# A change to a kernel

A Trainium2 kernel in raw Bass. Each change is traced through the code before it is run; then its result is given, and at the end why.

## The inputs

From the reference program:

~~~python
D_MODEL = 1024
BATCH = 1
SEQ = 256
DEPTH = 2
CHUNK = 64
HEAD_DIM = 64
D_POOL = D_MODEL // 4
POOL_WINDOWS = (2, 4, 8, 16)
N_POOL_GROUPS = len(POOL_WINDOWS)
POOL_GROUP = D_POOL // N_POOL_GROUPS
D_CHUNK = 3 * D_MODEL // 8
N_CHUNK_HEADS = D_CHUNK // HEAD_DIM
LEFT_CHUNKS = 8
BAND = (LEFT_CHUNKS + 1) * CHUNK
REL_CLIP = 128
D_SB = D_MODEL - D_POOL - D_CHUNK
N_SB_HEADS = D_SB // HEAD_DIM
SB_BLOCK = 128
D_IN = D_POOL + 3 * D_CHUNK + 3 * D_SB
D_FF = ((8 * D_MODEL // 3 + 127) // 128) * 128
N_EXPERTS = 8
TOP_K = 2
D_FF_EXPERT = D_FF
N_DENSE = (DEPTH + 1) // 2
N_MOE = DEPTH // 2
ALPHA = (2.0 * DEPTH) ** 0.25
BETA = (8.0 * DEPTH) ** -0.25
LN_EPS = 1e-5
RMS_EPS = 1e-6
NEG_INF = -1e30
DEPTH_2 = 4
N_MIXERS = 3
ROT_DIM = HEAD_DIM // 4
ROPE_THETA = 500000.0
NORM_EPS = 1e-6
D_FF_2 = 4 * D_MODEL
DIFF_HEADS = D_MODEL // (2 * HEAD_DIM)
DIFF_QK_WIDTH = DIFF_HEADS * 2 * HEAD_DIM
DIFF_V_DIM = 2 * HEAD_DIM
DENSE_Q_BLOCK = 128
MOBA_BLOCK = 256
def setup_inputs(seed=0):
    out = dict(first_inputs(seed))
    for name, value in second_inputs(seed + 1).items():
        if name != "x":
            out[name + "_2"] = value
    return out
def setup_inputs(seed=0):
    import zlib
    import numpy as np
    out = dict(_drawn_inputs(seed))
    spreads = {}
    factors = {'pool_scale': 3.129,
     'mlp_norm_g_2': 3.296,
     'diff_lam_q2_2': 4.708,
     'diff_subln_g_2': 3.842,
     'swa_b_in_2': 26.092,
     'swa_sinks_2': 18.114,
     'final_norm_g_2': 7.827}
    for name, (base, spread) in spreads.items():
        noise = np.random.default_rng([zlib.crc32(name.encode()), seed]).standard_normal(out[name].shape)
        drawn = base * np.exp(spread * noise) if base else spread * noise
        out[name] = __import__('jax').numpy.asarray(drawn.astype(out[name].dtype))
    for name, factor in factors.items():
        out[name] = (out[name] * factor).astype(out[name].dtype)
    return out
~~~

## The kernel

This version passes the check below. Parts that the changes do not touch are left out, as marked.

~~~python
import math
from contextlib import ExitStack
import concourse.bass as bass
from concourse import mybir
F32 = mybir.dt.float32
F32R = mybir.dt.float32r
I32 = mybir.dt.int32
U32 = mybir.dt.uint32
ALU = mybir.AluOpType
ACT = mybir.ActivationFunctionType
AX = mybir.AxisListType
P = 128
S, D = 256, 1024
NT = S // P
KT = D // P
HD = 64
# ... lines 17 to 21 left out
LN_EPS, RMS_EPS, NORM_EPS = 1e-5, 1e-6, 1e-6
# ... lines 23 to 25 left out
HYB, DIFF, MOBA, SWA = range(4)
KIND = [HYB, HYB, DIFF, MOBA, SWA, DIFF]
NL = len(KIND)
NSOFT = {HYB: 6, DIFF: 16, MOBA: 16, SWA: 16}
NSTICK = {HYB: 6, DIFF: 0, MOBA: 0, SWA: 0}
VW = {HYB: 64, DIFF: 128, MOBA: 64, SWA: 64}
OGRP = {HYB: 3, DIFF: 2, MOBA: 4, SWA: 4}
DIFF_INDEX = {2: 0, 5: 3}
LAMBDA_INIT = {l: 0.8 - 0.6 * math.exp(-0.3 * i) for l, i in DIFF_INDEX.items()}
DIFF_SLOT = {2: 0, 5: 1}
CHUNKS = {HYB: [(1280, 512), (1792, 512), (0, 512), (512, 512), (2304, 256), (1024, 256)],
          DIFF: [(0, 512), (1024, 512), (512, 512), (1536, 512), (2048, 512), (2560, 512)],
          MOBA: [(0, 512), (1024, 512), (512, 512), (1536, 512), (2048, 512), (2560, 512)],
          SWA: [(1024, 256), (0, 512), (512, 512)]}
LATE = {HYB: 2, DIFF: 2, MOBA: 2, SWA: 1}
ROPES = {DIFF: [[(0, 8), (16, 8)], [(8, 8), (24, 8)]], MOBA: [[(0, 8), (16, 8)], [(8, 8), (24, 8)]],
         SWA: [[(16, 2)], [(0, 8)]], HYB: []}
WIDTHS = {HYB: [512] * 5 + [256], DIFF: [512] * 8, MOBA: [512] * 8, SWA: [512] * 8}
# ... lines 44 to 53 left out
NAT = {HYB: 1, DIFF: 2, MOBA: 2, SWA: 2}
GRP0 = before([0 if l == 1 else len(WIDTHS[KIND[l]]) - NAT[KIND[l]] for l in range(NL)])
STEP0 = before([0 if l == 1 else 4 for l in range(NL)])
NORMED0 = before([{HYB: 6, DIFF: 8}.get(k, 0) for k in KIND])
NAT0 = before([0 if l == 1 else 2 * NAT[KIND[l]] for l in range(NL)])
ROOTS = [w for l in range(NL) for w in (
    [4, 2, 1, 1, 1, 1] if KIND[l] == HYB else [1, 1] + [2] * (8 * (KIND[l] == DIFF)) + [1, 1])] + [1, 1]
def proj_at(l, c, t):
    return EV0[l] + (2 * t + c if c < 2 else 2 * c + t) + 1
class Plan:
    def __init__(self):
# ... lines 65 to 68 left out
        for l in range(NL):
            k = KIND[l]
            self.proj.append([self.take(w // 256, ("proj_done", proj_at(l, c, 1)))
                              for c, (_, w) in enumerate(CHUNKS[k])])
            self.out.append(self.take(4))
# ... lines 74 to 85 left out
            else:
                ws = WIDTHS[k]
                s0 = STEP0[l]
                for g in range(len(ws) + 1):
                    if g < len(ws):
                        done = g0 + g - NAT[k] + 1
                        if k == HYB:
                            gate[g] = self.take(ws[g] // 256, ("gate_done", done) if g else ("step_done", s0 + 3))
                            up[g] = self.take(ws[g] // 256, ("up_done", done) if g else ("step_done", s0 + 4))
                        else:
                            up[g] = self.take(ws[g] // 256, ("up_done", done) if g >= 2 else ("step_done", s0 + 3 + g))
                    if g:
                        down[g - 1] = self.take(ws[g - 1] // 256)
            self.gate.append(gate)
            self.up.append(up)
            self.down.append(down)
    def take(self, n, last=None):
        out = []
        for i in range(n):
            slot = self.n % NR
            if last is not None and i == n - 1:
                self.freed.append(last)
            else:
                self.used[slot] += 1
                self.freed.append(("used", self.used[slot]))
            out.append(self.n)
# ... lines 112 to 129 left out
def build(nc, A, out, bias_scratch):
    with ExitStack() as ctx:
# ... lines 132 to 147 left out
        subg = sb("subg", [P, 2, 2 * HD])
# ... lines 149 to 158 left out
        rstd = sb("rstd", [P, 8, 16])
# ... lines 160 to 164 left out
        sq = sb("sq", [P, NT, 8])
# ... lines 166 to 241 left out
        names = ["swa_bias", "sinks", "pool_scale", "pool_w", "lam", "subg", "rel", "pos", "router", "pool_m",
# ... lines 243 to 251 left out
        var_ready, root_ready = sem("var_ready"), sem("root_ready")
# ... lines 253 to 262 left out
        pool_read, normed = sem("pool_read"), sem("parts_normed")
# ... lines 264 to 295 left out
        def gather_at(i, place):
            return {(1, 2): 0, (2, 1): 1, (2, 2): 2, (3, 0): 3, (3, 1): 4, (3, 2): 5, (4, 0): 6, (4, 1): 7}.get((i, place))
# ... lines 298 to 336 left out
        def late_used(l, i):
            n = late_parts(l)
            last = {HYB: (5, 6), SWA: (3, 6)}.get(KIND[l], (1, 5))
# ... lines 340 to 347 left out
        def stick_mask(at):
            return cst[:, at:at + 384].rearrange("p c -> p () c").broadcast_to([P, 2, 384])
# ... lines 350 to 360 left out
        def head_cols(l, j):
# ... lines 362 to 364 left out
            if k == DIFF:
# ... lines 366 to 377 left out
        def rotate(engine, link, parts, tmp_at):
            at, todo = 0, []
            for h0, n in parts:
# ... lines 381 to 386 left out
                for i, (a, c) in enumerate(((x1, 0), (x2, 1), (x2, 0), (x1, 1))):
                    table = cos_sin[:, c].rearrange("p t c -> p t () c").broadcast_to([P, NT, n, 8])
                    ins = engine.tensor_tensor(tmp[i], a, table, ALU.mult)
                todo.append((x1, x2, tmp))
# ... lines 391 to 397 left out
        def _(sp):
# ... lines 399 to 416 left out
            gains = [A["g_mix"][0], A["ln1_g"][0], A["ln1_b"][0], A["ln2_g"][0], A["ln2_b"][0],
                     A["g_mix"][1], A["ln1_g"][1], A["ln1_b"][1], A["ln2_g"][1], A["ln2_b"][1]]
            for l in range(4):
                gains += [A["attn_norm_g_2"][l], A["mlp_norm_g_2"][l]]
            gains.append(A["final_norm_g_2"])
            next_gain = [0]
            def load_gains(n):
                for _ in range(n):
# ... lines 425 to 427 left out
                    sp.dma_start(gain[u % 3][:], gains[u].partition_broadcast(P)).then_inc(gain_loaded[u % 3], 16)
                    next_gain[0] += 1
            def small():
# ... lines 431 to 436 left out
                sp.dma_start(subg[:], A["diff_subln_g_2"].partition_broadcast(P)).then_inc(got["subg"], 16)
# ... lines 438 to 461 left out
            def load_experts():
# ... lines 463 to 467 left out
                for g in range(n + 2):
                    if g < n:
                        gate(g)
                        if g == 0:
                            sp.wait_ge(normed, NORMED0[2])
# ... lines 473 to 479 left out
            for l in range(NL):
                for c, (col, width) in enumerate(CHUNKS[KIND[l]]):
                    load_cols(PLAN.proj[l][c], w_in[l], col, width)
                    if l == 0 and c == 0:
                        load_x(1)
                    if l == 0 and c == 1:
                        load_pool_m()
                        sp.dma_start(pool_w[:], A["pool_w"].rearrange("l g c d -> c l g d")).then_inc(
                            got["pool_w"], 16)
                    if l == 0 and c == 2:
                        sp.dma_start(cst[:, P:], A["cst"][:, P:]).then_inc(cst_loaded, 16)
                        small()
                    if c == (2 if KIND[l] == SWA else 3):
                        if l == 1:
                            load_toeplitz(1)
                        load_gains(3 if KIND[l] == HYB else 1)
                        if l == 2:
                            sp.wait_ge(normed, NORMED0[2])
                            sp.dma_start(swa_bias, A["swa_b_in_2"][0].partition_broadcast(P)).then_inc(
                                got["swa_bias"], 16)
                if l == 0:
                    sp.wait_ge(rel_done, 2)
                    sp.dma_start(bias_scratch, rel_rev[:]).then_inc(rel_stored, 16)
                    sp.wait_ge(rel_stored, 16)
                    load_toeplitz(0)
                for n in range(4):
                    load_rows(PLAN.out[l][n:n + 1], w_out[l], mixed_block(l, n) * 256)
                if l == 1:
                    load_experts()
                else:
                    load_dense(l)
            for t in range(NT):
                sp.wait_ge(y_done, t + 1)
                sp.dma_start(out[0, t * P:(t + 1) * P, :], y[:, t]).then_inc(stored, 16)
            sp.wait_ge(stored, 16 * NT)
        @block.gpsimd
        def _(pool):
            pool.wait_ge(cst_loaded, 16)
            done = [0]
            def roots(n):
                for _ in range(n):
                    r = done[0]
                    w = ROOTS[r]
                    pool.wait_ge(var_ready, r + 1)
                    pool.tensor_tensor(rstd[:, r % 8, 0:w], var[:, r % 8, 0:w], cst[:, C_HALF:C_HALF + w],
                                       ALU.pow).then_inc(root_ready, 1)
                    done[0] += 1
            def stick_masks(l):
                for p in range(NSTICK[KIND[l]] // 2):
                    pool.wait_ge(z_read, HEAD0[l] + 2 * p + 2)
                    if p < 2:
                        pool.wait_ge(qk_turned, HEAD0[l] // 2 + 3)
# ... lines 532 to 537 stand in the diff
                ins.then_inc(pchain, 1)
                pool.wait_ge(pchain, chain[0])
            for l in range(NL):
                if KIND[l] != HYB:
                    roots(2)
                if KIND[l] == SWA:
                    pool.wait_ge(rope_sin, 1)
# ... lines 545 to 551 stand in the diff
            pe.wait_ge(ident_loaded, 16)
            def turn(q, t):
                if q == 0:
                    pe.wait_ge(x_loaded[t], 16)
                else:
                    pe.wait_ge(nat_ready, 2 * (2 * (q // 3) - (q % 3 == 0)) + t + 1)
                for kq in range(2):
                    for k in range(4):
                        mm = pe.transpose(bank[2 * t + kq][:, k * P:(k + 1) * P],
                                          source(q)[:, t, (4 * kq + k) * P:(4 * kq + k + 1) * P], ident)
                    mm.then_inc(turned, 1)
            def turn_mixed(l, s):
                if KIND[l] in (MOBA, SWA):
                    pe.wait_ge(o_read, OG0[l] + (2, 2, 3, 4)[s])
                else:
                    pe.wait_ge(normed, NORMED0[l] + ((4, 4, 6, 6) if KIND[l] == HYB else (4, 4, 6, 8))[s])
                for i in range(4):
                    if s < 2 and KIND[l] != HYB:
                        t, k = s, i
                    else:
                        t, k = i // 2, 2 * mixed_block(l, s) + i % 2
                    mm = pe.transpose(bank[(2, 3, 0, 1)[s]][:, i * P:(i + 1) * P], y[:, t, k * P:(k + 1) * P], ident)
                mm.then_inc(turned, 1)
            def split_ready(u, half):
                pe.wait_ge(lo_ready[u % NR], u // NR * 2 + half + 1)
            def pool_means(l):
                pe.wait_ge(got["pool_m"], 16)
                pe.wait_ge(proj_ev, proj_at(l, 2, 1))
                pe.wait_ge(z_read, HEAD0[l] + NSTICK[HYB])
                for gp in range(2):
                    for g in range(2):
                        c = (2 * gp + g) * HD
                        for t in range(NT):
                            mm = pe.matmul(bank[gp][0:HD, g * S:(g + 1) * S], h_mix[:, t, c:c + HD],
                                           pool_m[:, t, 2 * gp + g, :], start=(t == 0), stop=(t == NT - 1))
                    mm.then_inc(pool_done, 1)
            def pool_map(l):
                pe.wait_ge(got["pool_w"], 16)
                pe.wait_ge(pool_copied, 2 * l + 2)
                for t in range(NT):
                    for g in range(4):
                        mm = pe.matmul(bank[1][:, t * D_POOL + g * HD:t * D_POOL + (g + 1) * HD],
                                       pool_t[:, g, t * P:(t + 1) * P], pool_w[:, l, g, :], start=True, stop=True)
                mm.then_inc(pool_out, 1)
            def project_part(l, c, j, t):
                units, width = PLAN.proj[l][c], CHUNKS[KIND[l]][c][1]
                u, k1 = units[j], 2048 // width
                hi, lo = as_k(whi[u % NH], k1), as_k(wlo[u % NR], k1)
                for k in range(k1):
                    if t == 0 and k % (k1 // 2) == 0:
                        split_ready(u, k // (k1 // 2))
                    kx = j * k1 + k
# ... lines 604 to 729 left out
            def rise(units, b, done):
                n = len(units)
                k1 = KT // n
                for j, u in enumerate(units):
# ... lines 734 to 743 left out
                    mm.then_inc(used[u % NR] if j < n - 1 else done, 1)
# ... lines 745 to 828 left out
            def keep_on(b, n):
                for _ in range(n):
                    pe.matmul(bank[b][:, :].rearrange("p (a c) -> p a c", a=4), minus[:, :],
                              minus[:, :].rearrange("p c -> p () c").broadcast_to([P, 4, P]), start=True, stop=True)
# ... lines 833 to 1016 left out
            def moe():
# ... lines 1018 to 1030 left out
                for g in range(8):
# ... lines 1032 to 1034 left out
                    counts.append(tokens_of(g))
# ... lines 1036 to 1053 left out
            def soft_heads(l):
                kind = KIND[l]
                n, dv, og, late = NSOFT[kind], VW[kind], OGRP[kind], late_parts(l)
                for i in range(n + 4):
# ... lines 1058 to 1116 left out
                    if 0 <= j < n:
                        s = SOFT0[l] + j
                        if j == 0:
                            pe.wait_ge(proj_ev, EV0[l] + {HYB: 12, SWA: 2}.get(kind, 10))
# ... lines 1121 to 1176 left out
        def _(act):
            chain = [0]
            def link(ins):
                chain[0] += 1
                ins.then_inc(achain, 1)
                act.wait_ge(achain, chain[0])
# ... lines 1183 to 1235 left out
            def sticks(l):
                third, fourth = PLAN.proj[l][2:4]
                def magnitudes(p):
# ... lines 1239 to 1241 left out
                    act.activation(stick_e(p), stick_e(p), ACT.Exp, scale=-1.0).then_inc(achain, 1)
# ... lines 1243 to 1281 left out
            def soft_heads(l):
                kind = KIND[l]
                n = NSOFT[kind]
                for i in range(max(n + (3 if kind == DIFF else 2), late_parts(l) + 6)):
# ... lines 1286 to 1302 left out
                    if 0 <= j < n and kind == DIFF:
# ... lines 1304 to 1323 left out
            def dense(l):
# ... lines 1325 to 1345 left out
                for g in range(NAT[k], n):
                    gate, up = PLAN.gate[l].get(g, []), PLAN.up[l][g]
                    fn, done, b = (ACT.Silu, gate_done, 0) if k == HYB else (ACT.Relu, up_done, 2 * (g % 2))
                    after(gate if k == HYB else up[:-1])
                    act.wait_ge(done, hb + g + 1)
# ... lines 1351 to 1466 left out
            def square():
                squares[0] += 1
                act.wait_ge(x_summed, squares[0])
                act.activation(y[:, 1], x[:, 1], ACT.Square, accum_out=sq[:, 1, 0:1]).then_inc(squared, 1)
# ... lines 1471 to 1483 left out
                if l == 1:
                    for t in range(NT):
                        ins = act.activation(xn_hi[:, t], x[:, t], ACT.Copy)
                    ins.then_inc(xn_hi_ready, 1)
                    act.wait_ge(gap, 1)
                    act.activation(topf[:, :, 4:5], topf[:, :, 3:4], ACT.Exp).then_inc(gap_exp, 1)
                    moe()
                    turn(6, 0)
                    hi(PLAN.proj[2][0][0] - 1 + NH)
                    square()
                    turn(6, 1)
                else:
                    dense(l)
                    norms(last_units(l), 3 * l + 3, l >= 1)
        @block.vector
        def _(dve):
            chain = [0]
            asked = [0]
            gains_at = [0]
            def link(ins):
                chain[0] += 1
                ins.then_inc(dchain, 1)
                dve.wait_ge(dchain, chain[0])
            def lo(u, halves=None):
                if u >= NU:
                    return
                if halves is None:
                    dve.wait_ge(hi_ready[u % NR], u // NR * 2 + 2)
                    dve.tensor_tensor(wlo[u % NR][:, :], raw[u % NR][:, :], whi[u % NH][:, :].bitcast(F32),
                                      ALU.subtract).then_inc(lo_ready[u % NR], 2)
                else:
                    for half in halves:
                        h = slice(half * 1024, (half + 1) * 1024)
                        dve.wait_ge(hi_ready[u % NR], u // NR * 2 + half + 1)
                        dve.tensor_tensor(wlo[u % NR][:, h], raw[u % NR][:, h], whi[u % NH][:, h].bitcast(F32),
                                          ALU.subtract).then_inc(lo_ready[u % NR], 1)
            def after(units):
                for u in units:
                    lo(u + NH)
            def turn(q, t):
                for kq in range(2):
                    n = 2 * t + kq
                    dve.wait_ge(t_hi, 4 * q + n + 1)
                    dve.tensor_tensor(xt_lo[:, 4 * kq:4 * kq + 4, t * P:(t + 1) * P],
                                      bank[n][:, :].rearrange("p (k s) -> p k s", k=4),
                                      xt_hi[:, 4 * kq:4 * kq + 4, t * P:(t + 1) * P].bitcast(F32),
                                      ALU.subtract).then_inc(t_lo, 1)
            def turn_mixed(l, s):
                dve.wait_ge(t_hi, 4 * (3 * l + 1) + s + 1)
                dve.tensor_tensor(mixed_cols(xt_lo, l, s), mixed_bank(l, s), mixed_cols(xt_hi, l, s).bitcast(F32),
                                  ALU.subtract).then_inc(t_lo, 1)
# ... lines 1535 to 1540 stand in the diff
                dve.wait_ge(root_ready, r + 1)
                return rstd[:, r % 8]
            def next_gain():
                u = gains_at[0]
                gains_at[0] += 1
                dve.wait_ge(gain_loaded[u % 3], 16 * (u // 3 + 1))
                return gain[u % 3]
            def acc_ready(acc, t):
                if t == 0:
                    dve.wait_ge(acc_done, acc + 1 - (acc > 3))
                else:
                    wait_used(dve, LAST_UNIT[acc])
            nat = [0]
            def gain_done(n):
                for _ in range(n):
                    dve.engine_nop().then_inc(gain_used, 1)
            def all_natural(n):
                nat[0] += 2
                dve.wait_ge(nat_ready, nat[0])
                gain_done(n)
            def layer_norm_sums(acc, t):
                if acc != 3:
                    acc_ready(acc, t)
                    for half in range(2):
                        c = slice(half * 512, (half + 1) * 512)
                        ins = dve.scalar_tensor_tensor(out=x[:, t, c], in0=x[:, t, c], scalar=ALPHA,
                                                       in1=bank[4 + 2 * t + half][:, :], op0=ALU.mult, op1=ALU.add)
                    link(ins)
                for half in range(2):
                    ins = dve.bn_stats(stats[:, t, half], x[:, t, half * 512:(half + 1) * 512])
                link(ins)
                link(dve.bn_aggr(mv[:, t], stats[:, t]))
                return ask_root(mv[:, t, 1:2], 1.0, LN_EPS, 1)
            def layer_norm_end(asked_root, t, g, b):
                link(dve.scalar_tensor_tensor(out=x[:, t], in0=x[:, t], scalar=mv[:, t, 0:1], in1=g[:],
                                              op0=ALU.subtract, op1=ALU.mult))
                r = root(asked_root)
                return dve.scalar_tensor_tensor(out=x[:, t], in0=x[:, t], scalar=r[:, 0:1], in1=b[:],
                                                op0=ALU.mult, op1=ALU.add)
            def add(acc, t):
                acc_ready(acc, t)
                for half in range(2):
                    c = slice(half * 512, (half + 1) * 512)
                    ins = dve.tensor_tensor(x[:, t, c], x[:, t, c], bank[4 + 2 * t + half][:, :], ALU.add)
                return ins
            def rms_sum():
                link(dve.tensor_tensor_reduce(y[:, 0], x[:, 0], x[:, 0], 1.0, 0.0, ALU.mult, ALU.add, sq[:, 0, 0:1]))
                return ask_root(sq[:, 0, 0:1], 1.0 / D, NORM_EPS, 1)
            def rms_sum_of_second():
                dve.wait_ge(squared, squares[0])
                return ask_root(sq[:, 1, 0:1], 1.0 / D, NORM_EPS, 1)
            def rms_end(asked_root, t, g, done):
                r = root(asked_root)
                dve.scalar_tensor_tensor(out=y[:, t], in0=x[:, t], scalar=r[:, 0:1], in1=g[:], op0=ALU.mult,
                                         op1=ALU.mult).then_inc(done, 1)
            def norms(units, acc, q, rms):
                final = q == 3 * NL
                g = next_gain()
                if rms:
                    done = y_done if final else nat_ready
                    link(add(acc, 0))
                    rms_end(rms_sum(), 0, g, done)
# ... lines 1603 to 1613 left out
                if rms:
# ... lines 1615 to 1617 left out
                    rms_end(rms_sum_of_second(), 1, g, done)
# ... lines 1619 to 1651 left out
            def reverse_rel():
                dve.wait_ge(got["rel"], 16)
                dve.tensor_copy(rel_rev[:, 127:REVW], rel_in[:, REL - 1::-1]).then_inc(rel_done, 1)
                dve.tensor_copy(rel_rev[:, 0:127], rel_in[:, REL - 1:REL].broadcast_to([12, 127])).then_inc(rel_done, 1)
            def setup():
# ... lines 1657 to 1683 left out
                for l, d in DIFF_SLOT.items():
                    link(dve.tensor_tensor(lam[:, 8 + d:9 + d], lam[:, 6 + d:7 + d], lam[:, 4 + d:5 + d], ALU.subtract))
                    link(dve.tensor_scalar(lam[:, 10 + d:11 + d], lam[:, 8 + d:9 + d], -LAMBDA_INIT[l], None, ALU.add))
                dve.wait_ge(got["subg"], 16)
                for l, d in DIFF_SLOT.items():
                    link(dve.tensor_scalar(subg[:, d], subg[:, d], 1.0 - LAMBDA_INIT[l], None, ALU.mult))
# ... lines 1690 to 1695 left out
            def project(l):
                for c in range(2):
                    add_bias(l, c, 0)
                for c in range(2 if KIND[l] == HYB else first_late(l)):
# ... lines 1700 to 1702 left out
                        add_bias(l, c, t)
                    if KIND[l] == SWA:
                        turn_pairs(l, c, EV0[l] + 3 + c)
                    after(units[-1:])
                    if l == 0 and c == 1:
                        reverse_rel()
                    if KIND[l] in (DIFF, MOBA) and c % 2 == 1:
                        turn_pairs(l, c // 2, EV0[l] + 2 * c + 2)
            def turn_pairs(l, part, evacuated):
                if l == 2 and part == 0:
                    dve.wait_ge(rope_sin, 1)
                dve.wait_ge(proj_ev, evacuated)
                ins = rotate(dve, link, ROPES[KIND[l]][part], rope_tmp[:, part])
                if KIND[l] == SWA and part == 0:
                    link(ins)
                    keys = h_qkv[:, :, D:D + 2 * HD].rearrange("p t (g c) -> p t g c", c=HD)
                    twice = h_qkv[:, :, TWICE:TWICE + 4 * HD].rearrange("p t (g i c) -> p t g i c", g=2, i=2)
                    for i in range(2):
                        ins = dve.tensor_copy(twice[:, :, :, i], keys)
                ins.then_inc(rope_done, 1)
            def finish_group(l, order, soft):
                kind = KIND[l]
                og, dv = OGRP[kind], VW[kind]
                if order % og != og - 1:
                    return
                gi = order // og
                o = OG0[l] + gi
                b = bank[6 + o % 2]
                j0 = order - og + 1
                dve.wait_ge(pv_done, HEAD0[l] + order + 1)
                src = b[:, 0:NT * og * dv].rearrange("p (t h c) -> p t h c", t=NT, c=dv)
                if not soft:
                    at = D_POOL + D_CHUNK + j0 * HD
                    link(dve.tensor_copy(y[:, :, at:at + og * HD].rearrange("p t (h c) -> p t h c", c=HD), src))
                else:
                    j0 -= NSTICK[kind]
                    j = slice(j0, j0 + og)
                    if kind == SWA:
                        link(dve.tensor_tensor(sums[:, :, j], sums[:, :, j], esink[:, :, j], ALU.add))
                    link(dve.reciprocal(rinv[:, :, j], sums[:, :, j]))
                    if kind == DIFF:
                        d = DIFF_SLOT[l]
                        link(dve.tensor_scalar(rinv[:, :, j0 + 1:j0 + 2], rinv[:, :, j0 + 1:j0 + 2],
                                               lam[:, 10 + d:11 + d], None, ALU.mult))
                    r = rinv[:, :, j].rearrange("p t h -> p t h ()").broadcast_to([P, NT, og, dv])
                    if kind == DIFF:
                        link(dve.tensor_tensor(o_tmp[:], src, r, ALU.mult))
                        h = j0 // 2
                        link(dve.tensor_tensor(y[:, :, h * P:(h + 1) * P], o_tmp[:, :, 0], o_tmp[:, :, 1], ALU.add))
                        for t in range(NT):
                            ins = dve.tensor_tensor_reduce(o_tmp[:, t, 0], y[:, t, h * P:(h + 1) * P],
# ... lines 1754 to 1762 stand in the diff
                                               ALU.mult))
                dve.engine_nop().then_inc(o_read, 1)
            def soft_heads(l):
                kind = KIND[l]
                n = NSOFT[kind]
                mask = cst[:, {HYB: C_CHUNK, SWA: C_WINDOW}.get(kind, C_CAUSAL):][:, 0:384]
                if kind == SWA:
                    dve.wait_ge(got["sinks"], 16)
                if kind == HYB:
                    early_gain = next_gain()
                for i in range(n + 4):
                    if i == 3 and kind == HYB:
                        finish_group(l, 2, False)
                    if i == 4 and kind == HYB:
                        finish_group(l, 5, False)
                    j = i - 1
                    if 0 <= j < n:
                        g, s = HEAD0[l] + NSTICK[kind] + j, SOFT0[l] + j
                        dve.wait_ge(scored, g + 1)
                        if s >= 4:
                            dve.wait_ge(pt_done, s - 3)
                        for t, c in enumerate((slice(0, P), slice(P, 3 * P))):
                            ins = dve.tensor_tensor_reduce(z[:, s % 4, c], bank[g % 2][:, c], mask[:, c], SCALE, -3e38,
                                                           ALU.add, ALU.max, mx[:, t, j:j + 1])
                        ins.then_inc(z_read, 1)
                        dve.wait_ge(z_read, g + 1)
                        if kind == SWA:
                            dve.tensor_scalar(nmx[:, :, j], mx[:, :, j], sinks[:, j:j + 1], -1.0, ALU.max,
                                              ALU.mult).then_inc(nmx_ready, 1)
                        else:
                            dve.tensor_scalar(nmx[:, :, j], mx[:, :, j], -1.0, None, ALU.mult).then_inc(nmx_ready, 1)
                    if i < late_parts(l):
                        for u, half in late_used(l, i):
                            lo(u + NH, (half,))
                    j = i - 3
                    if 0 <= j < n and kind != DIFF:
                        s = SOFT0[l] + j
                        dve.wait_ge(pt_done, s + 1)
                        dve.tensor_copy(pt[:, s % 4], pt_bank(l, j)[:, 0:384]).then_inc(pt_ready, 1)
                    if i >= late_parts(l):
                        for u, half in late_used(l, i):
                            lo(u + NH, (half,))
                    if i == 4 and kind == HYB:
                        asked_early = early_sums(l)
                    if i == 5 and kind == HYB:
                        early_norms(early_gain, asked_early)
                    if i == n + 1 + (kind == HYB):
                        for s in range(2):
                            turn_mixed(l, s)
                    j = i - 4
                    if 0 <= j < n:
# ... lines 1814 to 1820 left out
            def sticks(l):
# ... lines 1822 to 1831 left out
                                                  op0=ALU.max, op1=ALU.add))
                    dve.tensor_tensor(stick_e(p), stick_e(p), stick_mask(C_STRICT), ALU.mult).then_inc(sp_ready, 1)
                take_scores(0)
                after(third[:1])
                take_scores(1)
                take_scores(2)
                if l == 0:
                    dve.wait_ge(cst_loaded, 16)
                for p in range(3):
                    softplus(p)
                after(third[1:])
                dve.wait_ge(got["pool_scale"], 16)
                dve.wait_ge(pool_out, l + 1)
                dve.tensor_tensor(y[:, :, 0:D_POOL], bank[1][:, :].rearrange("p (t c) -> p t c", t=NT),
                                  pool_scale[:, l].rearrange("p c -> p () c").broadcast_to([P, NT, D_POOL]),
                                  ALU.mult).then_inc(pool_read, 1)
                dve.wait_ge(pool_read, l + 1)
                after(fourth[:1])
                stick_arguments(l, 0)
                stick_arguments(l, 1)
                after(fourth[1:])
                stick_arguments(l, 2)
            def stick_arguments(l, p):
                dve.wait_ge(zm_ready, STICK0[l] // 2 + p + 1)
                for h in range(2):
                    dve.wait_ge(c_done, STICK0[l] + 2 * p + h + 1)
                    dve.tensor_tensor(stick_a(p)[:, h], stick_a(p)[:, h], bank[4 + h][:, 0:384],
                                      ALU.subtract).then_inc(arg_ready, 1)
            def early_sums(l):
                for t in range(NT):
                    for i, (at, w) in enumerate(PARTS[0:2]):
                        to = i * STICKS
                        ins = dve.tensor_tensor_reduce(h_mix[:, t, to:to + w], y[:, t, at:at + w], y[:, t, at:at + w],
                                                       1.0 / w, 0.0, ALU.mult, ALU.add, part_sq[:, t, i:i + 1])
                link(ins)
                return ask_root(part_sq[:].rearrange("p t c -> p (t c)"), 1.0, RMS_EPS, 4)
            def scale_part(g, t, at, w, r):
                dve.scalar_tensor_tensor(out=y[:, t, at:at + w], in0=y[:, t, at:at + w], scalar=r, in1=g[:, at:at + w],
                                         op0=ALU.mult, op1=ALU.mult).then_inc(normed, 1)
            def early_norms(g, asked_root):
                r = root(asked_root)
                for t in range(NT):
                    for i, (at, w) in enumerate(PARTS[0:2]):
                        scale_part(g, t, at, w, r[:, 2 * t + i:2 * t + i + 1])
            def late_norm(l, g):
                at, w = PARTS[2]
                for t in range(NT):
                    ins = dve.tensor_tensor_reduce(h_mix[:, t, at:at + w], y[:, t, at:at + w], y[:, t, at:at + w],
                                                   1.0 / w, 0.0, ALU.mult, ALU.add, sq[:, t, 2:3])
                link(ins)
                r = root(ask_root(sq[:, :, 2], 1.0, RMS_EPS, 2))
                for t in range(NT):
# ... lines 1884 to 1897 stand in the diff
                parts = bank[4][:, 0:32].rearrange("p (t h e) -> p t h e", t=NT, h=2)
                link(dve.tensor_copy(gw[:], parts[:, :, 1]))
                link(dve.tensor_tensor(lg[:], parts[:, :, 0], gw[:], ALU.add))
                for t in range(NT):
                    ins = dve.max(top[:, t], lg[:, t])
                link(ins)
                for t in range(NT):
                    ins = dve.max_index(topi[:, t], top[:, t], lg[:, t])
                link(ins)
                dve.tensor_copy(topf[:, :, 0:2], topi[:, :, 0:2])
                dve.tensor_tensor(topf[:, :, 3:4], top[:, :, 1:2], top[:, :, 0:1], ALU.subtract).then_inc(gap, 1)
                dve.wait_ge(gap_exp, 1)
                link(dve.tensor_scalar(topf[:, :, 5:6], topf[:, :, 4:5], 1.0, None, ALU.add))
                link(dve.reciprocal(topf[:, :, 6:7], topf[:, :, 5:6]))
                link(dve.tensor_tensor(topf[:, :, 7:8], topf[:, :, 6:7], topf[:, :, 4:5], ALU.mult))
                for t in range(NT):
                    for i, dst in ((0, gw), (1, lg)):
                        ins = dve.tensor_scalar(dst[:, t], cst[:, C_IOTA:C_IOTA + 8], topf[:, t, i:i + 1],
                                                topf[:, t, 6 + i:7 + i], ALU.is_equal, ALU.mult)
                    for i, dst in ((0, chosen), (1, top)):
                        ins = dve.tensor_scalar(dst[:, t], cst[:, C_IOTA:C_IOTA + 8], topf[:, t, i:i + 1], None,
                                                ALU.is_equal)
                link(ins)
                dve.tensor_tensor(gw[:], gw[:], lg[:], ALU.add)
                dve.tensor_tensor(chosen[:], chosen[:], top[:], ALU.add).then_inc(gates, 1)
                dve.wait_ge(xn_hi_ready, 1)
                dve.tensor_tensor(xn_lo[:], x[:], xn_hi[:].bitcast(F32), ALU.subtract).then_inc(xn_lo_ready, 1)
                dve.wait_ge(ranked, 1)
                dve.tensor_copy(count[:], bank[3][:, 16:24])
                dve.tensor_copy(slot_of[:], bank[3][:, 0:16].rearrange("p (t e) -> p t e", t=NT)).then_inc(counted, 1)
                dve.wait_ge(counted, 1)
            def moe():
                gate, up, down = PLAN.gate[1], PLAN.up[1], PLAN.down[1]
                def place_tokens(e):
                    for t in range(NT):
                        ins = dve.tensor_scalar(perm[:, e % 2, t], iota[:], slot_of[:, t, e:e + 1], chosen[:, t, e:e + 1],
                                                ALU.is_equal, ALU.mult)
                    ins.then_inc(perm_ready, 1)
                def width(g):
                    return WIDTHS[HYB][g % NG]
                def product_b(g):
                    dve.wait_ge(up_b, g + 1)
                    dve.wait_ge(silu_b, g + 1)
                    dve.wait_ge(silu_a, g + 1)
                    if g:
                        dve.wait_ge(turned_b, g)
                    dve.tensor_tensor(e_hf[:, 1, 0:width(g)], e_sg[:, 1, 0:width(g)], bank[0][:, 0:width(g)],
                                      ALU.mult).then_inc(mid_b, 1)
                def product_a(g):
                    dve.wait_ge(up_a, g + 1)
                    dve.wait_ge(silu_a, g + 1)
# ... lines 1949 to 2038 left out
            def dense(l):
# ... lines 2040 to 2049 left out
                    product(l, 1)
                    after(second[1:])
                else:
                    square_of(l, 0)
                    square_of(l, 1)
                    after(first[:1])
                    square_of(l, 2)
                    take_nat(l, 0, 0)
                    after(first[1:])
                    take_nat(l, 0, 1)
                    after(second[:1])
                    square_of(l, 3)
                    after(second[1:])
                    for t in range(NT):
                        take_nat(l, 1, t)
                    after(PLAN.down[l][0])
                for g in range(NAT[k], n):
                    up, w = PLAN.up[l][g], 2 * ws[g]
                    after(PLAN.gate[l].get(g, []))
                    if k == HYB and g == 1:
                        take_nat(l, 0, 1)
                    after(up[:-1])
                    dve.wait_ge(act_done, hb + g + 1)
                    if g > NAT[k]:
                        dve.wait_ge(hl_ready, hb + g)
                    if k == HYB:
                        dve.wait_ge(up_done, hb + g + 1)
                        for i in range(len(up)):
                            c = slice(i * 512, (i + 1) * 512)
                            ins = dve.tensor_tensor(h_f[:, c], sg[:, c], bank[2 + i][:, :], ALU.mult)
                    else:
                        ins = dve.tensor_tensor(h_f[:, 0:w], sg[:, 0:w], sg[:, 0:w], ALU.mult)
                    ins.then_inc(h_mid, 1)
                    if g < n - 1:
                        after(up[-1:])
                    dve.wait_ge(hh_ready, hb + g + 1)
                    dve.tensor_tensor(h_lo[:, g % 2, 0:w], h_f[:, 0:w], h_hi[:, g % 2, 0:w].bitcast(F32),
                                      ALU.subtract).then_inc(hl_ready, 1)
                    after(PLAN.down[l][g - 1] if g < n - 1 else up[-1:])
                    if l == 0 and g == 1:
                        setup()
            for l in range(NL):
                if l == 0:
                    turn(0, 0)
                    for u in range(NH):
                        lo(u, (0, 1))
                    turn(0, 1)
                if KIND[l] == SWA:
                    dve.wait_ge(got["swa_bias"], 16)
                project(l)
                if KIND[l] == HYB:
# ... lines 2101 to 2108 stand in the diff
                        dve.wait_ge(x_loaded[t], 16)
                norms(PLAN.out[l], 2 * l, 3 * l + 2, KIND[l] != HYB)
                if l == 1:
                    gates_of(l)
                    moe()
                    norms_of_experts()
                else:
                    dense(l)
                    norms(last_units(l), 2 * l + 1, 3 * l + 3, l >= 1)
def constants():
    import numpy as np
    f = np.float32
    c = np.zeros((P, C_N), f)
    i = np.arange(P)[:, None]
    j = np.arange(P)[None, :]
    c[:, C_ID:C_ID + P] = i == j
    c[:, C_TRI:C_TRI + P] = i >= j
    c[:, C_ONE:C_ONE + P] = 1
    c[:, C_FLIP:C_FLIP + P] = 8.0 * (i + j == P - 1)
    kt = np.arange(S)[None, :]
    def two_tiles(ok):
        return np.where(np.concatenate([ok(i, kt[:, :P]), ok(i + P, kt)], axis=1), 0.0, NEG).astype(f)
    c[:, C_CAUSAL:C_CAUSAL + 384] = two_tiles(lambda q, k: k <= q)
    c[:, C_CHUNK:C_CHUNK + 384] = two_tiles(lambda q, k: k // 64 <= q // 64)
    c[:, C_WINDOW:C_WINDOW + 384] = two_tiles(lambda q, k: (k <= q) & (q - k < 128))
    strict = np.concatenate([i < kt, (i + P) < kt[:, P:]], axis=1)
    c[:, C_STRICT:C_STRICT + 384] = strict
    c[:, C_STRICTNEG:C_STRICTNEG + 384] = np.where(strict, 0.0, NEG)
    c[:, C_IOTA:C_IOTA + 8] = np.arange(8)
    c[:, C_INV:C_INV + 8] = (f(500000.0) ** (-np.arange(0, 16, 2, dtype=f) / f(16))).astype(f)
    c[:, C_HALF:C_HALF + 16] = -0.5
    c[:, C_ONECOL] = 1
    tq, ts = np.arange(S)[None, :], np.arange(S)[:, None]
    pm = np.zeros((P, NT, 4, S), f)
    for g, w in enumerate((2, 4, 8, 16)):
        m = ((tq >= ts) & (tq - ts < w)) / np.minimum(tq + 1.0, w) - (tq == ts)
        pm[:, :, g, :] = m.astype(f).reshape(NT, P, S).transpose(1, 0, 2)
    iota = np.broadcast_to(np.arange(S, dtype=f), (P, S)).copy()
    return {"cst": c, "pool_m": pm, "iota": iota}
_INS = ["x", "w_in", "pool_w", "pool_scale", "rel_bias", "g_mix", "w_out", "ln1_g", "ln1_b", "ln2_g", "ln2_b",
        "ffn_wg", "ffn_wu", "ffn_wd", "moe_router", "moe_wg", "moe_wu", "moe_wd", "positions_2", "attn_norm_g_2",
        "mlp_norm_g_2", "diff_w_in_2", "diff_w_out_2", "diff_lam_q1_2", "diff_lam_k1_2", "diff_lam_q2_2",
        "diff_lam_k2_2", "diff_subln_g_2", "moba_w_in_2", "moba_w_out_2", "swa_w_in_2", "swa_b_in_2", "swa_sinks_2",
        "swa_w_out_2", "mlp_w_up_2", "mlp_w_down_2", "final_norm_g_2"]
def kernel(**inputs):
    import numpy as np
    import concourse.bacc as bacc
    from concourse.bass_utils import run_bass_kernel_spmd as run
    nc = bacc.Bacc("TRN2", target_bir_lowering=False, num_devices=1)
    arrays = {name: np.ascontiguousarray(inputs[name]) for name in _INS}
    arrays.update(constants())
# ... lines 2160 to 2166 left out
~~~

## The check

Each version is built for the chip and then run in the instruction-level simulator with its race detector on. The run must end, and the outputs must be finite and agree with the reference within bounds. A version can fail by a data race, a semaphore race, a deadlock, NaN or inf, wrong values, a read of memory that it has not written, or a refusal by the build. The simulator fills memory that was never written with NaN and refuses most reads of bytes that still belong to an earlier tile.

## Change 1, to the kernel above

~~~diff
--- before.py
+++ after.py
@@ -532,6 +532,16 @@
                     else:
                         pool.wait_ge(pool_out, l + 1)
                     pool.tensor_tensor(stick_a(p), stick_z(p), stick_mask(C_STRICTNEG), ALU.add).then_inc(zm_ready, 1)
+            def diff_norms(l):
+                for h in range(8):
+                    r = done[0]
+                    roots(1)
+                    pool.wait_ge(root_ready, r + 1)
+                    for t in range(NT):
+                        v = y[:, t, h * P:(h + 1) * P]
+                        ins = pool.scalar_tensor_tensor(out=v, in0=v, scalar=rstd[:, r % 8, t:t + 1],
+                                                        in1=subg[:, DIFF_SLOT[l]], op0=ALU.mult, op1=ALU.mult)
+                    ins.then_inc(normed, 1)
             chain = [0]
             def link(ins):
                 chain[0] += 1
@@ -545,7 +555,9 @@
                     pool.wait_ge(proj_ev, EV0[l + 1])
                     rotate(pool, link, [(8, 8)], late_tmp).then_inc(late_rope_done, 1)
                 stick_masks(l)
-                roots({HYB: 6, DIFF: 10}.get(KIND[l], 2))
+                if KIND[l] == DIFF:
+                    diff_norms(l)
+                roots(6 if KIND[l] == HYB else 2)
             roots(2)
         @block.tensor
         def _(pe):
@@ -1535,6 +1547,8 @@
             def ask_root(src, scale, eps, w):
                 r = asked[0]
                 asked[0] += 1
+                if r >= 8:
+                    dve.wait_ge(root_ready, r - 7)
                 dve.tensor_scalar(var[:, r % 8, 0:w], src, scale, eps, ALU.mult, ALU.add).then_inc(var_ready, 1)
                 return r
             def root(r):
@@ -1754,9 +1768,7 @@
                                                            y[:, t, h * P:(h + 1) * P], 1.0, 0.0, ALU.mult, ALU.add,
                                                            sq[:, t, h:h + 1])
                         link(ins)
-                        head_asks.append(ask_root(sq[:, :, h], 1.0 / P, NORM_EPS, 2))
-                        if h:
-                            norm_head(l, h - 1)
+                        ask_root(sq[:, :, h], 1.0 / P, NORM_EPS, 2)
                     else:
                         at = (D_POOL if kind == HYB else 0) + j0 * HD
                         link(dve.tensor_tensor(y[:, :, at:at + og * dv].rearrange("p t (h c) -> p t h c", c=dv), src, r,
@@ -1884,14 +1896,6 @@
                     scale_part(g, t, at, w, r[:, t:t + 1])
                 dve.wait_ge(normed, NORMED0[l + 1])
                 gain_done(1)
-            def norm_head(l, h):
-                r = root(head_asks.pop(0))
-                for t in range(NT):
-                    v = y[:, t, h * P:(h + 1) * P]
-                    ins = dve.scalar_tensor_tensor(out=v, in0=v, scalar=r[:, t:t + 1], in1=subg[:, DIFF_SLOT[l]],
-                                                   op0=ALU.mult, op1=ALU.mult)
-                ins.then_inc(normed, 1)
-            head_asks = []
             def gates_of(l):
                 after(PLAN.out[1][-2:-1])
                 dve.wait_ge(logits, 1)
@@ -2101,8 +2105,6 @@
                     sticks(l)
                 soft_heads(l)
                 turn_mixed(l, 2)
-                if KIND[l] == DIFF:
-                    norm_head(l, 7)
                 turn_mixed(l, 3)
                 if l == 0:
                     for t in range(NT):
~~~

### Trace

1. The hunks in order.
 - Pool gains `diff_norms(l)`: per head one root, a wait on `root_ready`, two in-place `scalar_tensor_tensor` on `y`, reading `rstd` and `subg`, and one increment of `normed`.
 - Pool's layer loop: DIFF runs `diff_norms` and then `roots(2)`, where it ran `roots(10)`.
 - `ask_root`: for r >= 8 DVE waits `root_ready >= r - 7` before writing `var[:, r % 8]`.
 - `finish_group`: the head's ask stays, and the delayed `norm_head` call goes.
 - `norm_head` and `head_asks` go. With them go DVE's `root(...)` waits for these heads and DVE's DIFF increments of `normed`.
 - The layer loop loses `norm_head(l, 7)` between `turn_mixed(l, 2)` and `turn_mixed(l, 3)`.

2. Root numbering. `ROOTS` gives 6 entries for HYB, 12 for DIFF ([1,1], eight 2s, [1,1]) and 4 for MOBA and SWA, plus 2 at the end. Layer 0 has roots 0-5 and layer 1 has 6-11. Layer 2 starts at 12: `roots(2)` takes 12 and 13, `diff_norms` takes 14-21 and `roots(2)` takes 22 and 23. Layers 3 and 4 take 24-27 and 28-31. Layer 5 takes 32 and 33, heads 34-41, then 42 and 43, and the final pair is 44 and 45. Each DIFF layer still consumes 12. Width `w = 2` for heads matches the ask of `sq[:, :, h]`, two columns.

3. Does Pool read `rstd` too early? In `diff_norms`, `r = done[0]` is taken before `roots(1)`, so for head 0 of layer 2 r = 14 and slot 6. The pow increments `root_ready` to 15, and `pool.wait_ge(root_ready, r + 1)` waits for 15. Pool alone increments it, so 15 means that pow finished. The Trainium skill's GPSIMD page warns that consecutive Pool instructions are no barrier across cores; this wait is the completion wait it asks for, and partitions match besides. Head 7 has r = 21, slot 5, wait 22. All closed.

4. Can Pool overwrite an `rstd` slot still being read? Root 22 lands in slot 6, which head 0's multiply read as root 14. Both are on Pool, the reader is earlier, and Pool's wait `root_ready >= 16` on head 1's pow, issued after that multiply, covers it. For slots that DVE reads, such as root 13 in slot 5, the next writer is root 21, which waits `var_ready >= 22`. DVE's ask 21 follows its read of root 13, through links in `finish_group` that wait for later DVE work. That order stands.

5. Can DVE overwrite `var` before Pool reads it? The old path had head waits that kept asks close to roots; they are gone. Layer 2 head 0 asks r = 14 and now waits `root_ready >= 7`, meaning root 6 finished, the previous reader of slot 6. Head 7, r = 21, waits for 14, meaning root 13. Ask 22 waits for 15, root 14. The first guarded ask, r = 8, waits for 1, root 0. The guard names exactly the previous occupant each time, so no off-by-one remains.

6. Could that guard hang? Ask r waits on root r - 8, whose ask lies eight earlier in DVE's own order. For ask 22 Pool must finish root 14, needing only `var_ready >= 15` and its earlier queue. Between heads Pool waits only for `var_ready` and its own `root_ready`. Layer 2 has no stick masks (`NSTICK` is 0), and the rotate with `rope_sin` belongs to SWA, layer 4. In the HYB layers ask 8 needs root 0, taken in layer 0. No cycle forms.

7. Data in `y` for a head. DVE writes `y[:, :, h * P:(h + 1) * P]` from `o_tmp` inside `link`, then reads it in two `tensor_tensor_reduce`, and `link(ins)` waits before `ask_root`. Pool passes `var_ready >= r + 1` only after that ask, so DVE's write and both reads are over. Later heads touch other columns. For h = 7 the columns are 896-1023, inside D = 1024.

8. Who reads the normalized `y`? PE's `turn_mixed` waits `normed` at NORMED0 + (4, 4, 6, 8). For layer 2, NORMED0 is 12, giving 16, 16, 18 and 20. Stages 0 and 1 transpose k = 0..3, heads 0-3. Heads 0-3 bring 16 in head order. The stage column choice through `mixed_block` has its definition left out, but its waits are unchanged and the head order is unchanged. The increment sits on the t = 1 multiply; Pool cores are FIFO, so its completion on all cores covers t = 0.

9. Does DVE block itself without `norm_head`? At i = n + 1 = 17, `turn_mixed(l, 0)` needs `normed` 16, from heads asked at group orders 1, 3, 5 and 7, all issued earlier. `turn_mixed(l, 2)` and `(l, 3)` follow `soft_heads`, whose last trip i = 19 gives order 15 and head 7. Pool then delivers 20 unaided.

10. Later overwrites of `y`: `rms_sum` writes `y[:, 0]` on DVE after `add`, which waits `acc_done`. PE finishes that accumulation after the transposes gated at 20. ACT's `square` writes `y[:, 1]` after `x_summed`. So Pool's writes precede both through PE.

11. `normed` now has two incrementers. DVE makes 12 in layers 0 and 1, and `late_norm` ends with `dve.wait_ge(normed, NORMED0[l + 1])`. Pool's thirteenth follows `var_ready >= 15`, which follows those on DVE. No HYB layer comes afterwards, so DVE never increments again. SP's `wait_ge(normed, NORMED0[2])` is 12, still met by DVE's twelve; PE's 16-20 and 28-kind thresholds (layer 5 base 20, so 24-28) are Pool's alone. The counts do not mix.

12. `subg` is scaled by DVE in `setup`, called in layer 0, each inside `link`. Pool reads it in layer 2 behind a much later DVE ask. Slot `DIFF_SLOT` is 0 for layer 2 and 1 for layer 5, each 128 wide, matching `v`.

13. Operand legality: all operands are SBUF fp32 with 128 partitions and no PSUM, which Pool cannot touch. The scalar is a [P, 1] column. The Trainium skill does not say that Pool takes or refuses `scalar_tensor_tensor`; no printed line refuses it. Sharing of ports with DVE costs time only.

14. Weighing: the riskiest new access is Pool's in-place write of `y` between DVE's reductions and PE's transposes; `var_ready` closes the front and `normed` the back. The `var` reuse is closed by `dve.wait_ge(root_ready, r - 7)`. The one residue is builder acceptance of the Pool operation. The forecast is that the version passes.

Verdict before the run: it passes the check (chance of passing: 86 in 100).

### Result

The version was refused by the build.

~~~text
ValueError: I-1184: Engine Pool is invalid for TensorScalarPtr instruction. Must be DVE. A scalar_tensor_tensor runs only on the Vector engine (DVE), and the compiler refuses the program. Use nc.vector.scalar_tensor_tensor
  line 2166, in kernel: build(nc, aps, out, scratch)
  line 515, in build: @block.gpsimd
  line 559, in _: diff_norms(l)
  line 542, in diff_norms: ins = pool.scalar_tensor_tensor(out=v, in0=v, scalar=rstd[:, r % 8, t:t + 1],
~~~

## Trying a fix

The message refuses `pool.scalar_tensor_tensor` at line 542, reached through `diff_norms(l)` at line 559: a TensorScalarPtr instruction of this form runs only on DVE. Change 1 set this off by moving the old `norm_head` product to Pool with its operation unchanged. Step 13 left acceptance open and step 14 called it the one residue. The repair has to compute `(v * rstd) * subg` on Pool with an accepted operation. Pool's printed code already builds `tensor_tensor`, with `ALU.pow` and with broadcast operands. Two products can replace the refused one, but the second reads what the first wrote, so `link` must wait between them. Moving the call to DVE would undo the change. No other printed Pool line uses `scalar_tensor_tensor`.

~~~diff
--- before.py
+++ after.py
@@ -538,9 +538,9 @@
                     roots(1)
                     pool.wait_ge(root_ready, r + 1)
-                    for t in range(NT):
-                        v = y[:, t, h * P:(h + 1) * P]
-                        ins = pool.scalar_tensor_tensor(out=v, in0=v, scalar=rstd[:, r % 8, t:t + 1],
-                                                        in1=subg[:, DIFF_SLOT[l]], op0=ALU.mult, op1=ALU.mult)
-                    ins.then_inc(normed, 1)
+                    v = y[:, :, h * P:(h + 1) * P]
+                    scale = rstd[:, r % 8, 0:NT].rearrange("p t -> p t ()").broadcast_to([P, NT, P])
+                    weight = subg[:, DIFF_SLOT[l]].rearrange("p c -> p () c").broadcast_to([P, NT, P])
+                    link(pool.tensor_tensor(v, v, scale, ALU.mult))
+                    pool.tensor_tensor(v, v, weight, ALU.mult).then_inc(normed, 1)
             chain = [0]
             def link(ins):
~~~

Both products use `tensor_tensor`, which Pool already runs, and keep the order of the two multiplications. `link` is defined before the layer loop calls `diff_norms`; its shared `chain` keeps the `pchain` count right for the later `rotate`. `normed` still rises once per head, after both tiles. The new risk is the innermost broadcast of `rstd` on Pool. A race that the build refusal hid is also possible, though the printed waits cover the accesses, so a pass is likely. Chance of passing: 87 in 100.

The patched version passed the check.

The run confirms that the build accepts both Pool products, the innermost broadcast of `rstd` included, and that the check finds no race or wrong value; the patched version was not run on a chip. The patch cures the fault for the check and keeps the scaling on Pool. It gives up the fused form. "the printed waits cover the accesses" goes too far: PE's lines behind `acc_done` are left out.

## Why change 1 failed

The rule that decides the case comes from the build's message: a fused scalar and tensor product of this form belongs to the Vector engine alone. Before the change `norm_head` issued it on `dve`, so these lines were legal. The refusal comes while the Pool block is traced, at the first such call, for layer 2 with h = 0 and t = 0. No semaphore value or order of events matters.

On a chip. The build refuses this version, so no program exists and nothing reaches a chip.

The trace in hindsight. Step 13 went wrong. It checked memory, dtype and partitions, and for the operation went no further than "no printed line refuses it". Silence was taken as permission for an instruction new to that engine. The printed Pool code gave a warning: its compute calls are `pool.tensor_tensor` and, through `rotate`, `engine.tensor_tensor`, while the kernel before the change has every printed `scalar_tensor_tensor` on `dve`. Step 14 did name builder acceptance as the residue, yet still forecast a pass at 86.

Step 10's order is thinner than it reads: `acc_ready` waits on `acc_done` only for t = 0 and on `wait_used` for t = 1, and the PE lines behind it are left out. Step 4 says that DVE's ask 21 follows its read of root 13; by the root numbering that read falls in `norms_of_experts`, called at the end of layer 1, and its body is left out, so that is likely, not shown. The counts of roots, `var` slots and `normed` in steps 2, 5 and 11 recount correctly, and the patched version keeps those lines.

To carry over. When a change moves an instruction to another engine, check that this engine accepts that very instruction, not only its operands and memory. If no page grants it and the kernel issues it only on the old engine, treat acceptance as an open risk.
